# A change to a kernel

A Trainium2 kernel in raw Bass. Each change is traced through the code before it is run; then its result is given, and at the end why.

## The inputs

From the reference program:

~~~python
D_MODEL = 1024
BATCH = 1
SEQ = 128
DEPTH = 2
DEC_BATCH = 1
DEC_SEQ = 512
PAST_LEN = 128
GRID_W = 64
EPS = 1e-6
F_MIN = 1e-20
CHUNK = 64
H_A = 8
DK_A = 128
DV_A = D_MODEL // H_A
F_A = H_A * DK_A
DVT_A = H_A * DV_A
HGRN_IN = F_A + DVT_A + F_A + F_A + DVT_A
H_B = 4
DK_B = D_MODEL // 2 // H_B
DV_B = D_MODEL // H_B
KT_B = H_B * DK_B
DVT_B = H_B * DV_B
QKV_B = 2 * KT_B + DVT_B
GLA_RANK = 16
GATE_NORM = 16.0
CONV_K = 3
GLA_IN = QKV_B + DVT_B + 2 * GLA_RANK
P_HEADS = 8
N_KEYS = 128
N_EXPERTS = N_KEYS * N_KEYS
P_TOPK = 16
P_QDIM = 256
P_HALF = P_QDIM // 2
PEER_CHUNK = 128
N_A = (DEPTH + 1) // 2
N_B = DEPTH // 2
kernel_name = "hybrid_hgrn2_gla_peer_diffusion_step"
f32 = jnp.float32
_drawn_inputs = setup_inputs
def setup_inputs(seed: int = 0) -> dict:
    key = jax.random.key(seed)
    ks = jax.random.split(key, 26)
    nrm = lambda k, shape, s: jax.random.normal(k, shape, jnp.float32) * s
    return {
        "x_prompt": nrm(ks[0], (BATCH, SEQ, D_MODEL), 1.0),
        "x_sample": nrm(ks[1], (DEC_BATCH, DEC_SEQ, D_MODEL), 1.0),
        "state_hgrn": nrm(ks[2], (DEC_BATCH, N_A, 2, H_A, DK_A, DV_A), 0.5),
        "state_gla": nrm(ks[3], (DEC_BATCH, N_B, 2, H_B, DK_B, DV_B), 1.0),
        "c": nrm(ks[4], (DEC_BATCH, D_MODEL), 1.0),
        "c_ctx": nrm(ks[5], (D_MODEL,), 1.0),
        "ada_w": nrm(ks[6], (DEPTH, D_MODEL, 6 * D_MODEL), 0.5 * D_MODEL ** -0.5),
        "ada_b": nrm(ks[7], (DEPTH, 6 * D_MODEL), 0.02),
        "norm1_w": 1.0 + nrm(ks[8], (DEPTH, D_MODEL), 0.02),
        "norm2_w": 1.0 + nrm(ks[9], (DEPTH, D_MODEL), 0.02),
        "final_norm_w": 1.0 + nrm(ks[10], (D_MODEL,), 0.02),
        "hgrn_w_in": nrm(ks[11], (N_A, D_MODEL, HGRN_IN), D_MODEL ** -0.5),
        "hgrn_lb": nrm(ks[12], (N_A, 2, F_A), 0.5),
        "hgrn_gnorm_w": 1.0 + nrm(ks[13], (N_A, DV_A), 0.02),
        "hgrn_w_out": nrm(ks[14], (N_A, DVT_A, D_MODEL), DVT_A ** -0.5),
        "gla_w_in": nrm(ks[15], (N_B, D_MODEL, GLA_IN), D_MODEL ** -0.5),
        "gla_conv_w": nrm(ks[16], (N_B, CONV_K, CONV_K, QKV_B), 1.0 / CONV_K),
        "gla_w_gate": nrm(ks[17], (N_B, 2, GLA_RANK, KT_B), GLA_RANK ** -0.5),
        "gla_b_gate": nrm(ks[18], (N_B, 2, KT_B), 0.1),
        "gla_gnorm_w": 1.0 + nrm(ks[19], (N_B, DV_B), 0.02),
        "gla_w_out": nrm(ks[20], (N_B, DVT_B, D_MODEL), DVT_B ** -0.5),
        "peer_w_q": nrm(ks[21], (DEPTH, D_MODEL, P_HEADS * P_QDIM), D_MODEL ** -0.5),
        "peer_keys": nrm(ks[22], (DEPTH, P_HEADS, 2, N_KEYS, P_HALF), P_HALF ** -0.5),
        "peer_u": nrm(ks[23], (DEPTH, N_EXPERTS, D_MODEL), D_MODEL ** -0.5),
        "peer_v": nrm(ks[24], (DEPTH, N_EXPERTS, D_MODEL), 0.5),
    }
def setup_inputs(seed=0):
    import zlib
    import numpy as np
    out = dict(_drawn_inputs(seed))
    spreads = {}
    factors = {'state_hgrn': 8.0,
     'state_gla': 5.08,
     'norm2_w': 3.202,
     'final_norm_w': 2.923,
     'hgrn_gnorm_w': 5.205,
     'gla_gnorm_w': 8.0}
    for name, (base, spread) in spreads.items():
        noise = np.random.default_rng([zlib.crc32(name.encode()), seed]).standard_normal(out[name].shape)
        drawn = base * np.exp(spread * noise) if base else spread * noise
        out[name] = __import__('jax').numpy.asarray(drawn.astype(out[name].dtype))
    for name, factor in factors.items():
        out[name] = (out[name] * factor).astype(out[name].dtype)
    return out
~~~

## The kernel

This version passes the check below. Parts that the changes do not touch are left out, as marked.

~~~python
import numpy as np
from contextlib import ExitStack
import concourse.bass as bass
from concourse import mybir
F32 = mybir.dt.float32
F32R = mybir.dt.float32r
BF16 = mybir.dt.bfloat16
U32 = mybir.dt.uint32
I32 = mybir.dt.int32
ALU = mybir.AluOpType
ACT = mybir.ActivationFunctionType
AX = mybir.AxisListType
P = 128
# ... lines 14 to 16 left out
T = TS + TC
NT = T // P
HALF = T // 2
# ... lines 20 to 23 left out
LEVELS = [64, 32, 16, 8, 4, 2, 1]
NL = len(LEVELS)
# ... lines 26 to 33 left out
VEC = {}
def stage_semaphores(nc, stack, suffix):
    made = []
    def sem(name):
        made.append(nc.alloc_semaphore(f"{name}{suffix}"))
        return made[-1]
# ... lines 40 to 43 left out
    return sem
# ... lines 45 to 121 left out
def setup(nc, a, c, xT, x_sp):
    NB = 512
    NBL = 6 * D // NB
    with ExitStack() as s:
        sb = lambda n, sh, dt=F32: s.enter_context(nc.sbuf_tensor(n, sh, dt))
        sem = stage_semaphores(nc, s, "")
# ... lines 128 to 138 left out
        pt = [s.enter_context(nc.psum_tensor(f"pt{i}", [P, 4, P], F32)) for i in range(2)]
        pa = [s.enter_context(nc.psum_tensor(f"pa{i}", [P, 512], F32)) for i in range(2)]
        rows_in, x_in, consts, tr, ev, vecs, cready = (sem(n) for n in
            ("rows_in", "x_in", "consts", "tr", "ev", "vecs", "cready"))
        ada_in = [sem(f"ada_in{i}") for i in range(2)]
        ada_mm, mod_done, x_out, iot, sig, rows_z = (sem(n) for n in
# ... lines 145 to 187 left out
        def _(act):
# ... lines 189 to 191 left out
            for g in range(3 + 10):
                act.wait_ge(tr, g + 1)
                if g < 3:
                    act.activation(c["vec"][:, g * P:(g + 1) * P], pt[g % 2][:, 0, :], ACT.Copy).then_inc(ev, 1)
                else:
                    q = g - 3
                    t, k = q // 2, 4 * (q % 2)
                    act.activation(xT[:, k:k + 4, t * P:(t + 1) * P], pt[g % 2][:, :, :], ACT.Copy).then_inc(ev, 1)
# ... lines 200 to 204 left out
        def _(dve):
# ... lines 206 to 233 left out
            for l in range(DEPTH):
                bias = c["vec"][:, VEC["ada_b"] + 48 * l:VEC["ada_b"] + 48 * l + 48]
# ... lines 236 to 246 left out
        def _(pe):
# ... lines 248 to 250 left out
            for g in range(3 + 10):
                if g >= 2:
                    pe.wait_ge(ev, g - 1)
                if g < 3:
                    last = nc.tensor.transpose(pt[g % 2][:, 0, :], rows[:, g, :], c["ident"][:, :])
                else:
# ... lines 257 to 259 left out
                    for k in range(4):
                        kk = 4 * (q % 2) + k
                        last = nc.tensor.transpose(pt[g % 2][:, k, :], xin[:, q // 2, kk * P:(kk + 1) * P],
                                                   c["ident"][:, :])
                last.then_inc(tr, 1)
            pe.wait_ge(cready, 1)
            for l in range(DEPTH):
                with pe.Fori(0, NBL // 2) as i:
                    for b in range(2):
                        pe.wait_ge(ada_in[b], i * 16 + (16 * (l * NBL // 2) + 16))
                        for n in range(NB // P):
                            for k in range(DC):
                                dst = pa[l][:, bass.ds(i * (4 * NB // P) + (2 * (b * NB // P + n)), 2)]
                                last = nc.tensor.matmul(dst, ada[b][:, k, n * P:(n + 1) * P], cs[:, :, k],
                                                        start=(k == 0), stop=(k == DC - 1))
                        last.then_inc(ada_mm, 1)
def norm(nc, c, h_hi, h_lo, x_sp, layer, which):
    with ExitStack() as s:
        sb = lambda n, sh, dt=F32: s.enter_context(nc.sbuf_tensor(f"{n}_n{layer}{which}", sh, dt))
        sem = stage_semaphores(nc, s, f"_n{layer}{which}")
# ... lines 280 to 283 left out
        ms = [s.enter_context(nc.psum_tensor(f"ms{i}_n{layer}{which}", [P, 512], F32)) for i in range(2)]
        x_in, sq_done, summed, inv, rooted, hi_done, y_done, lo_done = (sem(n) for n in
# ... lines 286 to 293 left out
        def _(act):
# ... lines 295 to 301 left out
            for k in range(DC):
                act.wait_ge(y_done, k + 1)
                act.activation(h_hi[:, k, :], y[k % 2][:, :], ACT.Copy).then_inc(hi_done, 1)
        @block.tensor
        def _(pe):
            for k in range(DC):
                pe.wait_ge(sq_done, k + 1)
                for i, cols in halves():
                    last = nc.tensor.matmul(ms[i][:, 0:HALF], c["ones_d"][:, :], sq[k % 2][:, cols],
                                            start=(k == 0), stop=(k == DC - 1))
                last.then_inc(summed, 1)
        @block.vector
        def _(dve):
# ... lines 315 to 324 left out
            def modulate(k):
                nc.vector.tensor_mul(y[k % 2][:, :], xT[:, k, :], rs[:, :])
                dve.drain()
                for v, cols in parts():
                    nc.vector.tensor_scalar(y[k % 2][:, cols], y[k % 2][:, cols], c["scale_w"][:, k, v:v + 1],
                                            c["mod"][:, layer, sh + k, v:v + 1], ALU.mult, ALU.add)
# ... lines 331 to 338 left out
def split_product(nc, psum, w_hi, w_lo, x_hi, x_lo, cols):
    for k in range(DC):
        for w, x in ((w_hi, x_hi), (w_hi, x_lo), (w_lo, x_hi)):
            last = nc.tensor.matmul(psum, w[:, k, :], x[:, k, cols], start=(k == 0 and w is w_hi and x is x_hi),
                                    stop=(k == DC - 1 and w is w_lo))
    return last
def mixer(nc, a, c, mx, h_hi, h_lo, oT, og_sp, out, layer):
    NV, DV, NCH, TURNS, H = mx.nv, mx.dv, mx.nch, mx.turns, mx.heads
    w_in = a["gla_w_in" if mx.gla else "hgrn_w_in"][0].rearrange("(k p) n -> p k n", p=P)
    s0 = a["state_gla" if mx.gla else "state_hgrn"][0, 0]
    s_new = out[3 if mx.gla else 2][0, 0]
    L, E = len(mx.late), len(mx.early)
# ... lines 351 to 357 stand in the diff
    with ExitStack() as s:
        sb = lambda n, sh, dt=F32: s.enter_context(nc.sbuf_tensor(f"{n}_{tag}", sh, dt))
        sem = stage_semaphores(nc, s, f"_{tag}")
        ps = lambda n, sh: s.enter_context(nc.psum_tensor(f"{n}_{tag}", sh, F32))
        w_raw = [sb(f"w_raw{i}", [P, DC, P]) for i in range(2)]
        w_hi = [sb(f"w_hi{i}", [P, DC, P], F32R) for i in range(2)]
        w_lo = [sb(f"w_lo{i}", [P, DC, P], F32R) for i in range(2)]
        zc = sb("zc", [P, 2, T])
# ... lines 366 to 369 left out
        b2 = sb("b2", [P, 2, T])
        e2 = sb("e2", [P, 2, T])
        kd = sb("kdiag", [P, T])
        v = sb("v", [P, NV, T])
# ... lines 374 to 380 stand in the diff
        pA = [ps(f"pA{i}", [P, NL + 1, P]) for i in range(2)]
        pX = ps("pX", [P, 4, P])
        pO = ps("pO", [P, 4, P])
        (w_hi_done, w_lo_done, proj, copied, f_ready, ln_done, b_ready, pool_diff, e_ready, exp_done, qk_ready,
         ex_ready, turned, turned_out, kv, s_done, att, masked, o_done, o_out, s_in, s_out, og_done, og_out) = (
            sem(n) for n in ("w_hi_done", "w_lo_done", "proj", "copied", "f_ready", "ln_done", "b_ready",
# ... lines 387 to 394 stand in the diff
            lowT = sb("lowT", [P, T])
            wg_in, wg_zero, conv_done = (sem(n) for n in ("wg_in", "wg_zero", "conv_done"))
        block = s.enter_context(nc.Block())
        PRE = 1 if mx.gla else 0
        per_buf = [len([j for j in range(NCH) if j % 2 == b]) for b in range(2)]
        early_buf = [len([j for j in range(L, NCH) if j % 2 == b]) for b in range(2)]
        def column(h, j):
            _, col0, step = mx.chunks[j]
            return h * step + (col0 + (step if j >= L else 0))
# ... lines 404 to 407 left out
        def chunks_done(h, j):
            return h * NCH + (PRE + E + j + 1)
        def turn_of(j):
            return j
        def halves_done(h, turn, i):
            return h * (2 * TURNS) + (2 * (PRE + TURNS - L + turn) + i + 1)
        def before(h, j):
            if j >= 2 and not (isinstance(h, int) and h == -1 and j - 2 < L):
# ... lines 416 to 418 left out
            return -1, NCH - 1 if (NCH - 1) % 2 == j else NCH - 2
        def split_free(h, j):
            last = before(h, j)
            return last if last is None else 1 if last == "low" else chunks_done(h, last[0] * NCH + last[1])
        def used(h, j):
            last = before(h, j)
            return last if last is None else 2 if last == "low" else \
                halves_done(h, last[0] * TURNS + turn_of(last[1]), 1)
        def exponents(tensor_tensor, l):
            m = LEVELS[l]
            nb = T // (2 * m)
            bf, bb, qs, ks = (x.rearrange("p (n h m) -> p n h m", h=2, m=m) for x in
                              (b2[:, 0, :], b2[:, 1, :], ex[:, 0, l, :], ex[:, 1, l, :]))
            rf = bf[:, :, 0, m - 1:m].to_broadcast([P, nb, m])
            rb = bb[:, :, 1, 0:1].to_broadcast([P, nb, m])
            tensor_tensor(qs[:, :, 1, :], bf[:, :, 1, :], rf, ALU.subtract)
            tensor_tensor(ks[:, :, 0, :], rf, bf[:, :, 0, :], ALU.subtract)
            tensor_tensor(qs[:, :, 0, :], bb[:, :, 0, :], rb, ALU.subtract)
            tensor_tensor(ks[:, :, 1, :], rb, bb[:, :, 1, :], ALU.subtract)
        @block.sync
        def _(sp):
            def load(h, j):
                if split_free(h, j) is not None:
                    sp.wait_ge(w_lo_done, split_free(h, j))
                    alone(sp, sp_passed)
                sp.dma_start(w_raw[j % 2][:, :, :], w_in[:, :, bass.ds(column(h, j), P)]) \
                    .then_inc(w_loaded[j % 2], 16)
# ... lines 446 to 449 left out
            def head(h, final):
                sp.wait_ge(o_done, h * NT + 1)
                alone(sp, sp_passed)
                sp.wait_ge(s_out, h * 32 + 32)
                sp.dma_start(S[:, 0, 0, :], s0[0][bass.ds(h, 1)].rearrange("o p v -> p (o v)")).then_inc(s_in, 16)
                sp.dma_start(S[:, 1, 3, :], s0[1][bass.ds(h, 1)].rearrange("o p v -> p (o v)")).then_inc(s_in, 16)
                for j in range(2, NCH):
                    if j < L or not final:
                        load(h, j)
                if mx.gla and not final:
                    sp.wait_ge(proj, halves_done(h, -1, 1))
                    alone(sp, sp_passed)
# ... lines 462 to 474 stand in the diff
                sp.dma_start(w_raw[0][:, :, :], w_in[:, :, 3104 - P:3104]).then_inc(w_loaded[0], 16)
                sp.wait_ge(wg_zero, 1)
                load_gates(0)
            for j in range(L, NCH):
                load(-1, j)
            load(0, 0)
            load(0, 1)
# ... lines 482 to 487 left out
        def _(pool):
# ... lines 489 to 493 left out
            def head(h, final):
                for j in range(2, min(4, NCH)):
                    if j < L or not final:
                        lo(h, j)
                pool.wait_ge(b_ready, h + 1)
                for l in range(POOL_LEVELS):
                    exponents(pool.tensor_tensor, l)
# ... lines 501 to 512 left out
            for j in range(L, NCH):
# ... lines 514 to 520 left out
        def _(act):
            def hi(h, j):
                b = j % 2
                act.wait_ge(w_loaded[b], loaded_value(h, j))
                if used(h, j) is not None:
                    act.wait_ge(proj, used(h, j))
                act.activation(w_hi[b][:, :, :], w_raw[b][:, :, :], ACT.Copy).then_inc(w_hi_done, 1)
            def next_hi(h, j, final):
                if j + 2 < NCH:
                    if j + 2 < L or not final:
                        hi(h, j + 2)
                elif not final:
                    if NCH % 2 == 0:
                        hi(h + 1, j + 2 - NCH)
# ... lines 535 to 548 stand in the diff
                    d = n - E
                    bg = VEC["b_gate"] + 4 * d
                    copy(g2[:, d, :], L + n, h, ACT.Identity, bias=c["vec"][:, bass.ds(h + (bg + 1), 1)])
                    return
                if mx.gla:
                    copy(zc[:, n, :], L + n, h)
# ... lines 555 to 561 stand in the diff
                    act.wait_ge(og_out, h * 16 + 16)
                copy(og[:, n, :], NV + n, h)
                next_hi(h, NV + n, final)
            def head(h, final):
                if mx.gla:
# ... lines 567 to 571 left out
                    act.activation(b2[:, :, :], b2[:, :, :], ACT.Ln, bias=c["one"][:, 0:1])
                    act.drain().then_inc(ln_done, 1)
                    dests = [k2[:, 0, :], q[:, :], v[:, 0, :], v[:, 1, :]]
                    def sig(j):
                        act.wait_ge(conv_done, h * 4 + (j + 1))
                        act.activation(t2[:, j % 2, :], dests[j], ACT.Sigmoid).then_inc(sig_done, 1)
                    for j in range(2):
                        sig(j)
                        copy(zc[:, j, :], j, h)
                        next_hi(h, j, final)
                    output_gates(h, 0, final)
                    sig(2)
                    output_gates(h, 1, final)
                    act.drain().then_inc(og_done, 1)
                    sig(3)
                else:
                    act.drain()
                    act.activation(k2[:, :, :], g2[:, :, :], ACT.Sigmoid, scale=-1.0)
# ... lines 590 to 595 stand in the diff
                    act.activation(t2[:, :, :], t2[:, :, :], ACT.Ln).then_inc(ln_done, 1)
                    output_gates(h, 0, final)
                    act.drain().then_inc(og_done, 1)
                act.wait_ge(e_ready, h + 1)
# ... lines 600 to 611 stand in the diff
                            act.wait_ge(dve_diff, h * DVE_LEVELS + (l - POOL_LEVELS + 1))
                        act.activation(ex[:, :, l, :], ex[:, :, l, :], ACT.Exp).then_inc(ex_ready, 1)
                    if n < E + mx.extra and not final:
                        early(h, n)
                for t in range(NT):
                    act.wait_ge(o_done, h * NT + (1 + t + 1))
                    act.activation(oT[:, bass.ds(h * NV, NV), t * P:(t + 1) * P],
                                   pO[:, 0:NV, :], ACT.Copy).then_inc(o_out, 1)
            act.sem_inc(o_out, 1)
            if mx.gla:
                act.wait_ge(w_loaded[0], 16)
                act.activation(w_hi[0][:, :, :], w_raw[0][:, :, :], ACT.Copy).then_inc(w_hi_done, 1)
                for i, cols in halves():
                    act.wait_ge(proj, i + 1)
                    act.activation(lowT[:, cols], pp[i][:, 0:HALF], ACT.Copy).then_inc(copied, 1)
            hi(-1, L)
            hi(-1, L + 1)
            for n in range(E + mx.extra):
                early(-1, n)
# ... lines 631 to 634 left out
        def _(dve):
            def conv(h, j, dst, tap0, zsl):
                nc.vector.tensor_scalar(dst, zsl, tap_ap(h, 1, 1, tap0), None, ALU.mult)
# ... lines 638 to 664 left out
            def head(h, final):
                if mx.gla:
# ... lines 667 to 669 left out
                    def silu(j):
                        dve.wait_ge(sig_done, h * 4 + (j + 1))
                        nc.vector.scalar_tensor_tensor(dests[j], dests[j], scales[j], t2[:, j % 2, :],
                                                       ALU.mult, ALU.mult)
                    for j in range(4):
                        dve.wait_ge(copied, halves_done(h, L + j - TURNS if j < 2 else j - 2, 1))
                        conv(h, j, dests[j], where[j], zc[:, j % 2, :])
                        dve.drain().then_inc(conv_done, 1)
                        if j == 0:
# ... lines 679 to 682 left out
                            nc.vector.tensor_scalar(g2[:, :, :], g2[:, :, :], 1.0 / 16.0, None, ALU.mult)
# ... lines 684 to 691 left out
                    nc.vector.tensor_scalar(kd[:, :], k2[:, 0, :], 2.0, None, ALU.mult)
                    nc.vector.tensor_copy(k2[:, 1, :], k2[:, 0, :])
                    dve.drain()
                else:
                    dve.wait_ge(sig_done, h + 1)
                    for d in range(2):
                        oml = c["oml"][:, bass.ds(h + 8 * d, 1)]
                        nc.vector.tensor_scalar(t2[:, d, :], g2[:, d, :], oml, c["lb"][:, bass.ds(h + 8 * d, 1)],
                                                ALU.mult, ALU.add)
                        nc.vector.tensor_scalar(k2[:, d, :], k2[:, d, :], oml, None, ALU.mult)
                    dve.drain()
                    nc.vector.tensor_scalar(t2[:, :, :], t2[:, :, :], F_MIN, None, ALU.max)
                    dve.drain()
                    nc.vector.tensor_scalar(g2[:, :, :], t2[:, :, :], LN_LOW, LN_UP, ALU.is_lt, ALU.mult)
                    dve.drain()
# ... lines 707 to 712 stand in the diff
                    dve.drain()
                    scan(h)
                for d, e in ((0, P - 1), (1, 0)):
                    bv = b2[:, d, :].rearrange("p (n t) -> p n t", t=P)
# ... lines 717 to 725 stand in the diff
                dve.drain()
                for d in range(2):
# ... lines 728 to 744 stand in the diff
                    nc.vector.tensor_mul(ex[:, 0, l, :], ex[:, 0, l, :], q[:, :])
                    for d in range(2):
                        kv_ = k2[:, d, :].rearrange("p (n h m) -> p n h m", h=2, m=m)[:, :, d, :]
                        ks = ex[:, 1, l, :].rearrange("p (n h m) -> p n h m", h=2, m=m)[:, :, d, :]
                        nc.vector.tensor_mul(ks, ks, kv_)
                dve.drain().then_inc(weighted, 1)
                for t in range(NT):
                    dve.wait_ge(att, h * NT + (t + 1))
                    dve.wait_ge(o_done, h * NT + (1 + (t - 1 if t >= 2 else 0)))
                    nc.vector.tensor_mul(am[t % 2][:, :, :], pA[t % 2][:, :, :], c["level_mask"][:, :, :]) \
# ... lines 755 to 759 left out
        def _(pe):
            pe.sem_inc(o_done, 1)
            def free(h, turn, i):
                if not (isinstance(h, int) and h == -1 and PRE == 0 and turn == L):
                    pe.wait_ge(copied, halves_done(h, turn - 1, i))
            def project(h, j):
                pe.wait_ge(w_lo_done, chunks_done(h, j))
                for i, cols in halves():
# ... lines 768 to 774 stand in the diff
                    for d in range(2):
                        for i, cols in halves():
                            free(h, NCH + d, i)
                            nc.tensor.matmul(pp[i][:, 0:HALF], wg[96:128, d, :], lowT[96:128, cols],
                                             start=True, stop=True).then_inc(proj, 1)
# ... lines 780 to 804 stand in the diff
                pe.wait_ge(weighted, h + 1)
                pe.wait_ge(s_done, h * 8 + 8)
                def scores(t):
                    pe.wait_ge(masked, h * NT + (1 + (t - 1 if t >= 2 else 0)))
                    tok = slice(t * P, (t + 1) * P)
                    for l in range(NL):
                        nc.tensor.matmul(pA[t % 2][:, l, :], ex[:, 1, l, tok], ex[:, 0, l, tok], start=True, stop=True)
                    nc.tensor.matmul(pA[t % 2][:, NL, :], kd[:, tok], q[:, tok], start=True, stop=True) \
                        .then_inc(att, 1)
                scores(0)
                for t in range(NT):
# ... lines 816 to 818 left out
                    pe.wait_ge(o_out, h * NT + (1 + t))
                    tok = slice(t * P, (t + 1) * P)
                    for vv in range(NV):
                        dst = pO[:, vv, :]
                        terms = [(tt[:, 10 + t * NV + vv, :], am[t % 2][:, l, :]) for l in range(NL + 1)]
                        if t < NT - 1:
                            terms += [(S[:, d, t, vv * P:(vv + 1) * P], e2[:, d, tok]) for d in range(2)]
                        for n, (lhsT, rhs) in enumerate(terms):
                            last = nc.tensor.matmul(dst, lhsT, rhs, start=(n == 0), stop=(n == len(terms) - 1))
                    last.then_inc(o_done, 1)
            if mx.gla:
# ... lines 830 to 835 stand in the diff
            head(H - 1, True)
def mix_out(nc, a, c, mx, h_hi, h_lo, oT, og_sp, x_sp, layer):
    NV, H = mx.nv, mx.heads
    w_out = a["gla_w_out" if mx.gla else "hgrn_w_out"][0].rearrange("(k p) n -> p k n", p=P)
    gw = VEC["gla_g" if mx.gla else "hgrn_g"]
    with ExitStack() as s:
        sb = lambda n, sh, dt=F32: s.enter_context(nc.sbuf_tensor(f"{n}_mo{layer}", sh, dt))
        sem = stage_semaphores(nc, s, f"_mo{layer}")
        ps = lambda n, sh: s.enter_context(nc.psum_tensor(f"{n}_mo{layer}", sh, F32))
# ... lines 845 to 854 left out
        pp = [ps(f"pp{i}", [P, 512]) for i in range(4)]
        (x_in, og_in, sig_done, silu_done, sq_done, summed, ms_out, inv, rooted, y_done, hi_done, lo_done,
         w_hi_done, w_lo_done, proj, added, x_out) = (sem(n) for n in (
            "x_in", "og_in", "sig_done", "silu_done", "sq_done", "summed", "ms_out", "inv", "rooted", "y_done",
            "hi_done", "lo_done", "w_hi_done", "w_lo_done", "proj", "added", "x_out"))
        w_loaded = [sem(f"w_loaded{i}") for i in range(2)]
# ... lines 861 to 882 left out
        def _(act):
            def hi(b, i):
                act.wait_ge(w_loaded[b], i * 16 + 16)
                act.wait_ge(proj, i * 4 + (2 * b + 2))
                act.activation(w_hi[b][:, :, :], w_raw[b][:, :, :], ACT.Copy).then_inc(w_hi_done, 1)
            act.wait_ge(og_in, 16)
            for k in range(DC):
                if k >= 2:
                    act.wait_ge(silu_done, k - 1)
                act.activation(sg[k % 2][:, :], og[:, k, :], ACT.Sigmoid).then_inc(sig_done, 1)
            for g in range(H):
# ... lines 894 to 899 left out
                for k in range(g * NV, (g + 1) * NV):
                    act.wait_ge(y_done, k + 1)
                    act.activation(h_hi[:, k, :], y[k % 2][:, :], ACT.Copy).then_inc(hi_done, 1)
# ... lines 903 to 906 left out
        def _(pe):
            pe.sem_inc(proj, 4)
            for k in range(DC):
                pe.wait_ge(sq_done, k + 1)
                if k % NV == 0 and k:
                    pe.wait_ge(ms_out, k // NV)
                for i, cols in halves():
                    last = nc.tensor.matmul(ms[i][:, 0:HALF], c["ones_d"][:, :], sq[k % 2][:, cols],
                                            start=(k % NV == 0), stop=(k % NV == NV - 1))
                last.then_inc(summed, 1)
# ... lines 917 to 925 left out
        def _(dve):
            dve.sem_inc(added, 4)
            for k in range(DC):
                dve.wait_ge(sig_done, k + 1)
                nc.vector.tensor_mul(og[:, k, :], og[:, k, :], sg[k % 2][:, :]).then_inc(silu_done, 1)
            for g in range(H):
                dve.wait_ge(summed, (g + 1) * NV)
# ... lines 933 to 949 left out
            with dve.Fori(0, DC // 2) as n:
                for b in range(2):
                    for i in range(2):
                        dve.wait_ge(proj, n * 4 + (4 + 2 * b + i + 1))
                        src = pp[2 * b + i]
# ... lines 955 to 961 left out
def retrieve(nc, a, c, h_hi, h_lo, chosen, layer):
# ... lines 963 to 966 left out
    with ExitStack() as s:
        sb = lambda n, sh, dt=F32: s.enter_context(nc.sbuf_tensor(f"{n}_re{layer}", sh, dt))
        sem = stage_semaphores(nc, s, f"_re{layer}")
        ps = lambda n, sh: s.enter_context(nc.psum_tensor(f"{n}_re{layer}", sh, F32))
# ... lines 971 to 986 left out
        w_hi_done, w_lo_done, proj, q_out, k_turned, k_out, scored, read = (sem(n) for n in
            ("w_hi_done", "w_lo_done", "proj", "q_out", "k_turned", "k_out", "scored", "read"))
        w_loaded = [sem(f"w_loaded{i}") for i in range(2)]
        k_loaded = [sem(f"k_loaded{i}") for i in range(2)]
        dve_passed = sem("dve_passed")
# ... lines 992 to 1011 left out
        def _(act):
            act.sem_inc(k_out, 1)
            act.sem_inc(q_out, 1)
            with act.Fori(0, PH) as h:
                for b in range(2):
                    act.wait_ge(w_loaded[b], h * 16 + 16)
                    act.wait_ge(proj, h * 4 + (2 * b + 2))
                    act.activation(w_hi[b][:, :, :], w_raw[b][:, :, :], ACT.Copy).then_inc(w_hi_done, 1)
                for b in range(2):
                    act.wait_ge(scored, h * 2 + (b + 1))
                    act.wait_ge(k_turned, h * 2 + (2 + b + 1))
                    act.activation(kT[b][:, :], pk[:, :], ACT.Copy).then_inc(k_out, 1)
                    for i, cols in halves():
                        act.wait_ge(proj, h * 4 + (4 + 2 * b + i + 1))
                        act.activation(qT[b][:, cols], pq[i][:, 0:HALF], ACT.Copy).then_inc(q_out, 1)
        @block.tensor
        def _(pe):
# ... lines 1029 to 1031 left out
            with pe.Fori(0, PH) as h:
                for b in range(2):
                    pe.wait_ge(k_loaded[b], h * 16 + 16)
                    pe.wait_ge(k_out, h * 2 + (1 + b))
                    nc.tensor.transpose(pk[:, :], kraw[b][:, :], c["ident"][:, :]).then_inc(k_turned, 1)
                    pe.wait_ge(w_lo_done, h * 2 + (2 + b + 1))
                    for i, cols in halves():
                        pe.wait_ge(q_out, h * 4 + (1 + (2 * b - 1 + i if b else 0)))
                        split_product(nc, pq[i][:, 0:HALF], w_hi[b], w_lo[b], h_hi, h_lo, cols).then_inc(proj, 1)
# ... lines 1041 to 1043 left out
                    for t in range(NT):
                        last = nc.tensor.matmul(pS[b][:, t, :], qT[b][:, t * P:(t + 1) * P], kT[b][:, :],
                                                start=True, stop=True)
                    last.then_inc(scored, 1)
# ... lines 1048 to 1085 left out
def route(nc, c, chosen, gates_dram, layer):
    NCH_ = PH * TOPK
    GROUP = 4
    RING = 4
    PER = GROUP * RING
    with ExitStack() as s:
        sb = lambda n, sh, dt=F32: s.enter_context(nc.sbuf_tensor(f"{n}_ro{layer}", sh, dt))
        sem = stage_semaphores(nc, s, f"_ro{layer}")
        ps = lambda n, sh: s.enter_context(nc.psum_tensor(f"{n}_ro{layer}", sh, F32))
# ... lines 1095 to 1113 left out
        iot, sub_done, exp_done, compared, eqd, summed, gated, tr, tr_out, hot, mm, staged, stored = (sem(n) for n in
# ... lines 1115 to 1131 left out
        def _(dve):
# ... lines 1133 to 1172 left out
            def sums(t):
                for b in range(2):
                    dve.wait_ge(eqd, 2 * t + b + 1)
                    nc.vector.tensor_reduce(found[b][:, t, :], eq[b][:, :, :], AX.X, ALU.add).then_inc(summed, 1)
            compare(0)
            sums(0)
            for t in range(NT):
# ... lines 1180 to 1183 left out
                with dve.Fori(0, P // PER) as i:
                    for g in range(RING):
                        dve.wait_ge(mm, i * RING + (t * (P // GROUP) + g + 1))
                        for u in range(GROUP):
# ... lines 1188 to 1191 left out
                            last = nc.vector.tensor_scalar(second[:, slot, :], iota128[:, :],
                                                           turned[:, 1, bass.ds(col, 1)], None, ALU.is_equal)
                        last.then_inc(hot, 1)
# ... lines 1195 to 1197 left out
        def _(pe):
            pe.sem_inc(mm, RING)
            def turn(t):
# ... lines 1201 to 1204 left out
                for n, src in enumerate((found[0][:, t, :], found[1][:, t, :], gt[:, t].rearrange("p h k -> p (h k)"))):
                    last = nc.tensor.transpose(pt[:, n, :], src, c["ident"][:, :])
                last.then_inc(tr, 1)
            for t in range(NT):
                turn(t)
                with pe.Fori(0, P // PER) as i:
                    for g in range(RING):
                        pe.wait_ge(hot, i * RING + (t * (P // GROUP) + g + 1))
                        pe.wait_ge(staged, i * RING + (t * (P // GROUP) + g + 1))
                        for u in range(GROUP):
                            last = nc.tensor.matmul(pg[g][:, u, :], second[:, g * GROUP + u, :],
                                                    first[:, g * GROUP + u, :], start=True, stop=True)
                        last.then_inc(mm, 1)
        @block.scalar
        def _(act):
# ... lines 1220 to 1222 left out
            def turn_out(t):
                act.wait_ge(tr, t + 1)
                act.activation(turned[:, :, t * P:(t + 1) * P], pt[:, 0:3, :], ACT.Copy).then_inc(tr_out, 1)
            for t in range(NT):
# ... lines 1227 to 1229 left out
                with act.Fori(0, P // PER) as i:
                    for g in range(RING):
                        act.wait_ge(mm, i * RING + (RING + t * (P // GROUP) + g + 1))
                        act.activation(stage[:, :, bass.ds(i * PER + g * GROUP, GROUP)],
                                       pg[g][:, :, :].rearrange("p t i -> p i t"), ACT.Copy).then_inc(staged, 1)
# ... lines 1235 to 1243 left out
def experts(nc, a, c, h_hi, h_lo, x_sp, gates_dram, layer):
# ... lines 1245 to 1248 left out
    with ExitStack() as s:
        sb = lambda n, sh, dt=F32: s.enter_context(nc.sbuf_tensor(f"{n}_ex{layer}", sh, dt))
        sem = stage_semaphores(nc, s, f"_ex{layer}")
        ps = lambda n, sh: s.enter_context(nc.psum_tensor(f"{n}_ex{layer}", sh, F32))
# ... lines 1253 to 1266 left out
        (turned, u_hi_done, u_lo_done, dotted, gelu_done, coef_done, c_hi_done, c_lo_done, v_hi_done, v_lo_done,
         v_mm, added, x_in, x_out, x_added) = (sem(n) for n in (
            "turned", "u_hi_done", "u_lo_done", "dotted", "gelu_done", "coef_done", "c_hi_done", "c_lo_done",
            "v_hi_done", "v_lo_done", "v_mm", "added", "x_in", "x_out", "x_added"))
        u_in, v_in, g_in = ([sem(f"{n}{i}") for i in range(2)] for n in ("u_in", "v_in", "g_in"))
# ... lines 1272 to 1323 left out
        def _(act):
# ... lines 1325 to 1330 left out
            def step(n, r, chunk):
# ... lines 1332 to 1336 left out
                act.activation(v_hi[r % 4][:, :], v_raw[b][:, :], ACT.Copy).then_inc(v_hi_done, 1)
                for i, cols in halves():
# ... lines 1339 to 1341 left out
                    act.activation(coef[b][:, cols], pu[i][:, 0:HALF], ACT.Gelu).then_inc(gelu_done, 1)
                act.wait_ge(coef_done, n + 3)
                act.activation(c_hi[r % 4][:, :], coef[b][:, :], ACT.Copy).then_inc(c_hi_done, 1)
            schedule(act, lambda n: turn_hi(0, 0), step, lambda ch: None)
        @block.vector
        def _(dve):
# ... lines 1348 to 1358 left out
            def accumulate(chunk):
                for g in range(REG):
                    k, i = g // 2, g % 2
                    dve.wait_ge(v_mm, chunk * REG + (2 * REG + g + 1))
                    dst = acc[:, k, i * HALF:(i + 1) * HALF]
                    nc.vector.tensor_add(dst, dst, pv[g % BANKS][:, 0:HALF]).then_inc(added, 1)
# ... lines 1365 to 1386 left out
        def _(pe):
# ... lines 1388 to 1390 left out
            def turn(n, r):
# ... lines 1392 to 1411 left out
            def step(n, r, chunk):
# ... lines 1413 to 1417 left out
                for i, cols in halves():
                    split_product(nc, pu[i][:, 0:HALF], uT_hi[b], uT_lo[b], h_hi, h_lo, cols).then_inc(dotted, 1)
# ... lines 1420 to 1425 left out
            def last(chunk):
# ... lines 1427 to 1430 left out
def finish(nc, c, x_sp, out):
    with ExitStack() as s:
        sb = lambda n, sh, dt=F32: s.enter_context(nc.sbuf_tensor(f"{n}_fi", sh, dt))
        sem = stage_semaphores(nc, s, f"_fi")
        ps = lambda n, sh: s.enter_context(nc.psum_tensor(f"{n}_fi", sh, F32))
# ... lines 1436 to 1441 left out
        x_in, sq_done, summed, inv, rooted, scaled, tr, tr_out, stored = (sem(n) for n in
# ... lines 1443 to 1453 left out
        def _(act):
# ... lines 1455 to 1461 left out
            for n in range(2 * NT):
                act.wait_ge(tr, n + 1)
                act.activation(y[:, n // 2, (n % 2) * 512:(n % 2 + 1) * 512],
                               pt[n % 2][:, :, :].rearrange("p a b -> p (a b)"), ACT.Copy).then_inc(tr_out, 1)
        @block.tensor
        def _(pe):
            for k in range(DC):
                pe.wait_ge(sq_done, k + 1)
                for i, cols in halves():
                    last = nc.tensor.matmul(ms[i][:, 0:HALF], c["ones_d"][:, :], sq[k % 2][:, cols],
                                            start=(k == 0), stop=(k == DC - 1))
                last.then_inc(summed, 1)
            pe.wait_ge(scaled, 1)
            for n in range(2 * NT):
                if n >= 2:
                    pe.wait_ge(tr_out, n - 1)
                for k in range(4):
                    last = nc.tensor.transpose(pt[n % 2][:, k, :],
                                               xT[:, 4 * (n % 2) + k, (n // 2) * P:(n // 2 + 1) * P], c["ident"][:, :])
                last.then_inc(tr, 1)
# ... lines 1482 to 1512 left out
~~~

## The check

Each version is built for the chip and then run in the instruction-level simulator with its race detector on. The run must end, and the outputs must be finite and agree with the reference within bounds. A version can fail by a data race, a semaphore race, a deadlock, NaN or inf, wrong values, a read of memory that it has not written, or a refusal by the build. The simulator fills memory that was never written with NaN and refuses most reads of bytes that still belong to an earlier tile.

## Change 1, to the kernel above

~~~diff
--- before.py
+++ after.py
@@ -351,7 +351,7 @@
     POOL_LEVELS = 3
     DVE_LEVELS = NL - POOL_LEVELS
     NTR = 10 + NT * NV
-    NG = (NTR + 3) // 4
+    NG = (NTR + 7) // 8
     KVR = 4 // NV
     WITH_STATE = [(0, 0), (0, 1), (0, 2), (0, 4), (1, 3), (1, 2), (1, 1), (1, 4)]
     tag = "gla" if mx.gla else "hgrn"
@@ -374,7 +374,7 @@
         og = sb("og", [P, NV, T])
         ex = sb("ex", [P, 2, NL, T])
         am = [sb(f"am{i}", [P, NL + 1, P]) for i in range(2)]
-        tt = sb("tt", [P, NG * 4, P])
+        tt = sb("tt", [P, NTR, P])
         S = sb("S", [P, 2, NT, DV])
         ebl = sb("ebl", [P, 2, NT])
         pp = [ps(f"pp{i}", [P, 512]) for i in range(2)]
@@ -387,8 +387,8 @@
                              "pool_diff", "e_ready", "exp_done", "qk_ready", "ex_ready", "turned", "turned_out",
                              "kv", "s_done", "att", "masked", "o_done", "o_out", "s_in", "s_out", "og_done",
                              "og_out"))
-        weighted, dve_diff, sig_done, sp_passed, act_passed = (sem(n) for n in
-            ("weighted", "dve_diff", "sig_done", "sp_passed", "act_passed"))
+        weighted, dve_diff, sig_done, q_sig_done, sp_passed, act_passed = (sem(n) for n in
+            ("weighted", "dve_diff", "sig_done", "q_sig_done", "sp_passed", "act_passed"))
         w_loaded = [sem(f"w_loaded{i}") for i in range(2)]
         if mx.gla:
             wg = sb("wg", [P, 2, P])
@@ -462,13 +462,13 @@
                     load_gates(h + 1)
                 sp.wait_ge(og_done, h + 1)
                 sp.dma_start(og_sp[bass.ds(h * NV, NV)].rearrange("n p t -> p n t"), og[:, :, :]).then_inc(og_out, 16)
+                if not final:
+                    load(h + 1, 0)
+                    load(h + 1, 1)
                 sp.wait_ge(s_done, h * 8 + 8)
                 for d in range(2):
                     sp.dma_start(s_new[d][bass.ds(h, 1)].rearrange("o p v -> p (o v)"), S[:, d, 4, :]) \
                         .then_inc(s_out, 16)
-                if not final:
-                    load(h + 1, 0)
-                    load(h + 1, 1)
             sp.sem_inc(s_out, 32)
             sp.sem_inc(og_out, 16)
             if mx.gla:
@@ -535,14 +535,12 @@
                     elif j == NCH - 1:
                         hi(h + 1, 0)
                         hi(h + 1, 1)
-            def copy(dst, turn, h, func=ACT.Copy, also=None, bias=None):
+            def copy(dst, turn, h, func=ACT.Copy, bias=None):
                 for i, cols in halves():
                     act.wait_ge(proj, halves_done(h, turn, i))
                     if bias is not None:
                         alone(act, act_passed)
                     kw = {"bias": bias} if bias is not None else {}
-                    if also is not None:
-                        act.activation(also[:, cols], pp[i][:, 0:HALF], ACT.Sigmoid)
                     act.activation(dst[:, cols], pp[i][:, 0:HALF], func, **kw).then_inc(copied, 1)
             def early(h, n):
                 if mx.gla and n >= E:
@@ -555,7 +553,7 @@
                 elif n < 2:
                     copy(g2[:, n, :], L + n, h)
                 else:
-                    copy(zc[:, 0, :], L + n, h, also=zc[:, 1, :])
+                    copy(zc[:, 0, :], L + n, h)
                 next_hi(h, L + n, False)
             def output_gates(h, n, final):
                 if n == 0:
@@ -590,6 +588,7 @@
                     act.drain()
                     act.activation(g2[:, :, :], g2[:, :, :], ACT.Sigmoid)
                     act.drain().then_inc(sig_done, 1)
+                    act.activation(zc[:, 1, :], zc[:, 0, :], ACT.Sigmoid).then_inc(q_sig_done, 1)
                     copy(v[:, 0, :], 0, h)
                     next_hi(h, 0, final)
                     act.wait_ge(f_ready, h + 1)
@@ -600,12 +599,14 @@
                 act.activation(e2[:, :, :], b2[:, :, :], ACT.Exp)
                 act.activation(t2[:, :, :], t2[:, :, :], ACT.Exp)
                 act.drain().then_inc(exp_done, 1)
+                if not final:
+                    early(h, 0)
                 for g in range(NG):
-                    n = min(4, NTR - 4 * g)
+                    n = min(8, NTR - 8 * g)
                     act.wait_ge(turned, h * NG + (g + 1))
-                    act.activation(tt[:, 4 * g:4 * g + n, :], pX[:, 0:n, :], ACT.Copy).then_inc(turned_out, 1)
-                for n in range(4):
-                    for l in range(2 * n, min(2 * n + 2, NL)):
+                    act.activation(tt[:, 8 * g:8 * g + n, :], pA[g % 2][:, 0:n, :], ACT.Copy).then_inc(turned_out, 1)
+                for n, levels in ((1, (0, 1, 2)), (2, (3, 4, 5, 6)), (3, ())):
+                    for l in levels:
                         if l < POOL_LEVELS:
                             act.wait_ge(pool_diff, h * POOL_LEVELS + (l + 1))
                         else:
@@ -707,6 +708,7 @@
                     nc.vector.scalar_tensor_tensor(t2[:, :, :], g2[:, :, :], 1.0, t2[:, :, :], ALU.add, ALU.mult)
                     dve.drain().then_inc(f_ready, 1)
                     nc.vector.tensor_add(kd[:, :], k2[:, 0, :], k2[:, 1, :])
+                    dve.wait_ge(q_sig_done, h + 1)
                     nc.vector.tensor_mul(q[:, :], zc[:, 0, :], zc[:, 1, :])
                     dve.wait_ge(ln_done, h + 1)
                     nc.vector.scalar_tensor_tensor(g2[:, :, :], g2[:, :, :], LN_FIX, t2[:, :, :], ALU.mult, ALU.add)
@@ -717,9 +719,6 @@
                     nc.vector.tensor_tensor(t2[:, d, :].rearrange("p (n t) -> p n t", t=P),
                                             bv[:, :, e:e + 1].to_broadcast([P, NT, P]), bv, ALU.subtract)
                 dve.drain().then_inc(e_ready, 1)
-                for l in range(POOL_LEVELS, NL):
-                    exponents(nc.vector.tensor_tensor, l)
-                    dve.drain().then_inc(dve_diff, 1)
                 dve.wait_ge(exp_done, h + 1)
                 for d, e in ((0, P - 1), (1, 0)):
                     nc.vector.tensor_copy(ebl[:, d, :], e2[:, d, :].rearrange("p (n t) -> p n t", t=P)[:, :, e])
@@ -728,17 +727,20 @@
                     nc.vector.tensor_mul(e2[:, d, :], e2[:, d, :], q[:, :])
                     nc.vector.tensor_mul(t2[:, d, :], t2[:, d, :], k2[:, d, :])
                 dve.drain().then_inc(qk_ready, 1)
+                for l in range(POOL_LEVELS, NL):
+                    exponents(nc.vector.tensor_tensor, l)
+                    dve.drain().then_inc(dve_diff, 1)
                 dve.wait_ge(s_in, h * 32 + 32)
                 for i, (d, t) in enumerate(WITH_STATE):
                     dve.wait_ge(kv, h * 8 + (i // KVR + 1) * KVR)
                     r = (i % KVR) * NV
+                    update = (pX, pO)[i // KVR % 2][:, r:r + NV, :].rearrange("p a b -> p (a b)")
                     if t == NT - 1:
-                        nc.vector.tensor_copy(S[:, d, t, :], pX[:, r:r + NV, :].rearrange("p a b -> p (a b)"))
+                        nc.vector.tensor_copy(S[:, d, t, :], update)
                     else:
                         nxt = t + 1 if d == 0 else t - 1
                         nc.vector.scalar_tensor_tensor(S[:, d, nxt, :], S[:, d, t, :], ebl[:, d, t:t + 1],
-                                                       pX[:, r:r + NV, :].rearrange("p a b -> p (a b)"),
-                                                       ALU.mult, ALU.add)
+                                                       update, ALU.mult, ALU.add)
                     dve.drain().then_inc(s_done, 1)
                 for l, m in enumerate(LEVELS):
                     dve.wait_ge(ex_ready, h * NL + (l + 1))
@@ -768,7 +770,7 @@
                     free(h, j, i)
                     split_product(nc, pp[i][:, 0:HALF], w_hi[j % 2], w_lo[j % 2], h_hi, h_lo, cols).then_inc(proj, 1)
             def project_early(h):
-                for j in range(L, NCH):
+                for j in range(L + 1, NCH):
                     project(h, j)
                 if mx.gla:
                     pe.wait_ge(wg_in, h * 32 + 64)
@@ -780,25 +782,28 @@
             def head(h, final):
                 for j in range(L):
                     project(h, j)
+                if not final:
+                    project(h, L)
                 pe.wait_ge(qk_ready, h + 1)
                 for g in range(NG):
-                    if g:
-                        pe.wait_ge(turned_out, h * NG + g)
-                    for r in range(min(4, NTR - 4 * g)):
-                        n = 4 * g + r
+                    if g >= 2:
+                        pe.wait_ge(turned_out, h * NG + (g - 1))
+                    for r in range(min(8, NTR - 8 * g)):
+                        n = 8 * g + r
                         if n < 10:
                             src = t2[:, n // NT, (n % NT) * P:(n % NT + 1) * P]
                         else:
                             t, vv = (n - 10) // NV, (n - 10) % NV
                             src = v[:, vv, t * P:(t + 1) * P]
-                        last = nc.tensor.transpose(pX[:, r, :], src, c["ident"][:, :])
+                        last = nc.tensor.transpose(pA[g % 2][:, r, :], src, c["ident"][:, :])
                     last.then_inc(turned, 1)
                 pe.wait_ge(turned_out, h * NG + NG)
+                pe.wait_ge(o_out, h * NT + 1)
                 for i, (d, t) in enumerate(WITH_STATE):
-                    if i >= KVR and i % KVR == 0:
-                        pe.wait_ge(s_done, h * 8 + i)
+                    if i >= 2 * KVR and i % KVR == 0:
+                        pe.wait_ge(s_done, h * 8 + (i - KVR))
                     r = (i % KVR) * NV
-                    nc.tensor.matmul(pX[:, r:r + NV, :], tt[:, d * NT + t, :],
+                    nc.tensor.matmul((pX, pO)[i // KVR % 2][:, r:r + NV, :], tt[:, d * NT + t, :],
                                      tt[:, 10 + t * NV:10 + t * NV + NV, :], start=True, stop=True).then_inc(kv, 1)
                 if not final:
                     project_early(h)
@@ -830,6 +835,7 @@
                 pe.wait_ge(w_lo_done, 1)
                 for i, cols in halves():
                     split_product(nc, pp[i][:, 0:HALF], w_hi[0], w_lo[0], h_hi, h_lo, cols).then_inc(proj, 1)
+            project(-1, L)
             project_early(-1)
             with pe.Fori(0, H - 1) as h:
                 head(h, False)
~~~

### Trace

1. The hunks in order:
 - `NG` becomes `(NTR + 7) // 8`.
 - `tt` shrinks to `NTR` blocks.
 - A new semaphore `q_sig_done` is added, six names for six strings.
 - SP issues `load(h + 1, 0/1)` before the `s_done` wait.
 - `copy` loses `also`, and the hgrn q copy writes only `zc[:, 0, :]`.
 - ACT computes `zc[:, 1, :]` after `sig_done`.
 - ACT runs `early(h, 0)` before the transpose copies, reads `pA[g % 2]` in groups of 8, and regroups the levels.
 - DVE waits `q_sig_done`.
 - DVE exponents move behind `qk_ready`.
 - State updates alternate between `pX` and `pO`.
 - PE projects chunk `L` before `qk_ready`, transposes into `pA`, and waits `o_out` before the kv matmuls.
 - The prologue gains `project(-1, L)`.

2. Shapes. `NT` is 5 (640 tokens). For hgrn `NV` is 1, `NTR` = 15, `NG` = 2, with groups of 8 and 7. For gla `NV` is 2, `NTR` = 20, `NG` = 3, with groups 8, 8, 4. The highest `tt` block read is 10 + 4*NV + NV - 1, which is 14 or 19, inside `NTR`. `pA[i]` is [P, 8, P] fp32, 4 KiB or two banks, so slots 0..7 exist and each 512-byte transpose stays inside one bank. PSUM allocation is unchanged.

3. Could the transposes overwrite `pA` while DVE still reads the previous head's scores? PE first does `pe.wait_ge(qk_ready, h + 1)`. That increment sits on a DVE drain placed after the previous head's `am` products in DVE order, so those reads are over. For gla g=2 writes `pA[0]` after `turned_out >= 3h + 1`, which is ACT's copy of g=0. The scores start after `turned_out >= h*NG + NG`. Closed on both sides.

4. Could kv matmuls collide in `pX`/`pO`? hgrn has `KVR` = 4: i = 0..3 go to `pX`, 4..7 to `pO`, with no reuse. gla has `KVR` = 2: i = 0,1 `pX`; 2,3 `pO`; at i=4 PE waits `s_done >= 8h + 2` before `pX`; at i=6 `8h + 4` before `pO`. DVE waits `kv >= 8h + (i // KVR + 1)*KVR`, so it reads a bank only after its whole group has landed. While DVE reads one bank, PE writes the other; the Trainium skill's PSUM page names a collision only for the same bank and quadrant.

5. `pO` also holds the previous head's output, which ACT evacuates. `pe.wait_ge(o_out, h * NT + 1)` with the initial `act.sem_inc(o_out, 1)` means 1 at h=0, 6 at h=1: every earlier copy. The new output matmuls into `pO` come after `pe.wait_ge(s_done, h * 8 + 8)`, so DVE's last update read is over. `start=True` on each kv block may clear the bank's bits, but no kv block accumulates across matmuls.

6. The q sigmoid: who writes `zc[:, 0, :]` and is it visible? `early(h-1, 2)` or the prologue copies it. In the head ACT runs `act.drain()`, the g2 sigmoid and another drain before reading it, so the same-engine read-after-write is fenced. `q_sig_done` rises once per head, final included, and DVE waits `h + 1` before the product. The rewrite in `early(h, 2)` and the next `zc[:, 1, :]` follow `e_ready`, a drain after the product. Closed.

7. Does the earlier `early(h, 0)` destroy anything? hgrn writes `g2[:, 0, :]`; DVE's reads for the scan precede `e_ready`, already waited. gla writes `zc[:, 0, :]`; the conv reads of it also precede `e_ready`. The copy waits `proj` of turn `L`, now issued by `project(h, L)`.

8. Cycle on PE: `project(h, L)` waits `w_lo_done` of chunk `L` and `copied` of turn `L - 1`. The latter comes from `output_gates`, before ACT's `e_ready` wait. hgrn, L=2: `lo(h, 2)` is the first Pool item and `hi(h, 2)` follows `copy(v...)`. gla, L=4: `hi(h, 4)` comes from `next_hi(h, 2)`; Pool's later `lo` sits in left-out lines behind `b_ready` and exponents. `b_ready` comes from DVE's scan, which none of the printed lines tie to `qk_ready`.

9. Cycle via ACT: in gla `early(h, 0)` calls `next_hi(h, 4)` and so `hi(h + 1, 0)`, which needs `load(h + 1, 0)`. If SP still waited `s_done` first, ACT would wait SP, SP would wait DVE, and DVE's `kv` would wait `turned_out` from ACT. The moved load stands before `s_done`: it needs `og_done` (already incremented by ACT) and `w_lo_done` of chunk (h, 4). `hi` also needs `proj` of (h, 4), which PE did first. So that chain ends. In hgrn `early(h, 0)` calls `hi(h, 4)`, loaded near SP's head start after `lo(h, 2)`; SP's `load(h + 1, 0)` waits `lo(h, 4)`, which follows that `hi`.

10. `early(h, 1)` stands before levels 3..6 on ACT and waits PE's `project_early`, behind all kv matmuls. These need `s_done` from DVE, whose exponents now precede the updates but wait for nothing from ACT after `exp_done` except `kv`. `turned_out` was given earlier. DVE waits `ex_ready` only after its eight updates. No cycle.

11. Moved exponents: `b2` is read later by DVE. ACT's next overwrite in gla follows its `dve_diff` waits of this head; DVE's own rewrite is in queue order after drains. `ex` readers of the previous head ended at `att`, waited by DVE. Level tuples (0,1,2), (3,4,5,6) cover `NL` = 7, with pool levels 0..2.

12. Order counts: projections still run 0..NCH-1 with `project_early` from `L + 1`; in the prologue `project(-1, L)` keeps the first turn. Early turns 0..3 are all issued once (n = 0, then 1, 2, 3), limited by `E + mx.extra`, so `copied`, `proj` and `w_hi_done` keep their sequence.

13. The riskiest new access is the kv write into `pO`, closed by `pe.wait_ge(o_out, h * NT + 1)` and the later `s_done` wait. The likeliest trap, the SP/ACT cycle in gla, is closed by the moved loads. The remaining doubt is Pool's left-out lines. The forecast is a pass.

Verdict before the run: it passes the check (chance of passing: 88 in 100).

### Result

The version passed the check.

## Why change 1 passed

A near version deadlocked:

~~~text
DeadlockException: Deadlock detected!
simulate(): machine quiescent with 15 timeline(s) still parked — deadlock:
  Core 0: ACT waits for SP, SP waits for DVE, DVE waits for PE, PE waits for ACT.
  The program has branches, so an instruction said to be still to come may never run.
  Core 0: ACT is stuck at I-16053 (FusedRegOps, just before kernel.py:527): w_loaded0_gla (Sem130) is 80 and must be >= 96. SP I-7867 (DMACopy, kernel.py:444) adds 16 on each pass of its loop, and SP is stuck in that loop at I-7928; 3 more instructions would add to it.
[cut]
~~~

From that version to this one:

~~~diff
--- before.py
+++ after.py
@@ -463,11 +463,11 @@
                 sp.wait_ge(og_done, h + 1)
                 sp.dma_start(og_sp[bass.ds(h * NV, NV)].rearrange("n p t -> p n t"), og[:, :, :]).then_inc(og_out, 16)
+                if not final:
+                    load(h + 1, 0)
+                    load(h + 1, 1)
                 sp.wait_ge(s_done, h * 8 + 8)
                 for d in range(2):
                     sp.dma_start(s_new[d][bass.ds(h, 1)].rearrange("o p v -> p (o v)"), S[:, d, 4, :]) \
                         .then_inc(s_out, 16)
-                if not final:
-                    load(h + 1, 0)
-                    load(h + 1, 1)
             sp.sem_inc(s_out, 32)
             sp.sem_inc(og_out, 16)
~~~

The weak point is the gla head, where ACT runs `early(h, 0)` before the `tt` copies. It calls `next_hi(h, 4, False)`. With six chunks that means `hi(h + 1, 0)`, which waits on `w_loaded[0]` for `load(h + 1, 0)`.

In the near version that load stood after SP's `sp.wait_ge(s_done, h * 8 + 8)`. The message gives the cycle ACT, SP, DVE, PE, ACT. The code fits: SP waits for `s_done` from DVE, DVE for `kv` from PE, and PE likely for `turned_out`, which ACT reaches only after `early(h, 0)`.

The count fits head 0. `w_loaded[0]` gets 16 for the low-rank chunk, 16 for each of chunk 4 and `load(0, 0)` in the prologue, and 32 for chunks 2 and 4 of the head: 80. `load(1, 0)` would make 96.

The passing version puts both loads after the `og` store and before the `s_done` wait. Their remaining waits need nothing behind ACT's block: `og_done` is already given, and the splits of chunks 4 and 5 depend on `hi(h, 4)` and `hi(h, 5)`, issued in `output_gates(h, 0, final)` and `output_gates(h, 1, final)`. Pool's `lo` for those chunks is in left-out lines; the pass shows it arrives. The deciding rule comes from code and message: no queue may hold a needed issue behind a wait that depends on its consumer.

On a chip. No chip run of this version is shown, and a pass in the simulator leaves that open.

The trace in hindsight. The forecast was right. Step 9 decided it: it drew the ACT, SP, DVE, PE cycle and closed it with the load placed before `s_done`, as the near run confirms.

One false step: step 10 says DVE waits for "nothing from ACT after `exp_done` except `kv`". `kv` is incremented by PE's matmuls, and DVE also waits `s_in` from SP's loads before the updates. The same step says that the kv matmuls need `s_done`; that is so in gla alone, because with `KVR` = 4 the hgrn loop never reaches `i >= 2 * KVR`. Its conclusion still holds.

Step 8 rested on Pool's left-out lines for `lo(h, 4)`, and step 9's chain needs the same split. The pass settles that doubt for the simulator.

To carry over. When a consumer's work is moved earlier on one engine's queue, find the load that feeds it and check that the issuing queue does not hold it behind a wait that depends on that consumer's later work.
